# A change to a kernel

A Trainium2 kernel in Tile for eight cores. Each change is traced through the code before it is run; then its result is given, and at the end why.

## The inputs

From the reference program:

~~~python
D_MODEL = 1024
BATCH = 1
SEQ = 512
DEPTH = 2
EPS = 1e-6
HG_HEADS = 4
HG_HEAD_DIM = 128
HG_DIM = HG_HEADS * HG_HEAD_DIM
GLA_HEADS = 4
GLA_DK = 64
GLA_DV = 128
GLA_KDIM = GLA_HEADS * GLA_DK
GLA_VDIM = GLA_HEADS * GLA_DV
GLA_RANK = 16
GLA_TAU = 16.0
LA_CHUNK = 64
NSA_HEADS = 8
NSA_KV_GROUPS = 2
NSA_REP = NSA_HEADS // NSA_KV_GROUPS
NSA_DH = 64
NSA_DIM = NSA_HEADS * NSA_DH
NSA_KV_DIM = NSA_KV_GROUPS * NSA_DH
CMP_STRIDE = 16
CMP_BLK = 2 * CMP_STRIDE
CMP_HID = 128
SLC_BLK = 64
N_SEL = 16
WIN = 512
Q_BLOCK = 128
ROPE_THETA = 500000.0
ROT_DIM = NSA_DH // 4
N_BRANCH = 3
FF_DIM = ((8 * D_MODEL // 3 + 255) // 256) * 256
IN_SPLITS = (HG_DIM, HG_DIM, HG_DIM, HG_DIM,
             GLA_KDIM, GLA_KDIM, GLA_VDIM, GLA_RANK, GLA_VDIM,
             NSA_DIM, NSA_KV_DIM, NSA_KV_DIM, NSA_KV_DIM, NSA_KV_DIM, NSA_KV_DIM, NSA_KV_DIM,
             3 * NSA_HEADS,
             N_BRANCH * D_MODEL)
IN_COLS = sum(IN_SPLITS)
_drawn_inputs = setup_float32
def setup_float32(seed: int = 0) -> dict:
    key = jax.random.key(0)
    k = jax.random.split(key, 24)
    L, D = DEPTH, D_MODEL
    def nrm(kk, shape, scale):
        return jax.random.normal(kk, shape, jnp.float32) * scale
    def gain(kk, shape):
        return 1.0 + 0.02 * jax.random.normal(kk, shape, jnp.float32)
    return {
        'x': nrm(k[0], (BATCH, SEQ, D), 1.0),
        'norm1_g': gain(k[1], (L, D)),
        'w_in': nrm(k[2], (L, D, IN_COLS), D ** -0.5),
        'hg_lb': nrm(k[3], (L, HG_DIM), 0.5),
        'hg_norm_g': gain(k[4], (L, HG_DIM)),
        'gla_w2': nrm(k[5], (L, GLA_RANK, GLA_KDIM), GLA_RANK ** -0.5),
        'gla_b': nrm(k[6], (L, GLA_KDIM), 0.1),
        'gla_norm_g': gain(k[7], (L, GLA_VDIM)),
        'cmp_pos_k': nrm(k[8], (L, CMP_BLK, NSA_DH), 0.1),
        'cmp_pos_v': nrm(k[9], (L, CMP_BLK, NSA_DH), 0.1),
        'cmp_w1_k': nrm(k[10], (L, CMP_BLK * NSA_DH, CMP_HID), (CMP_BLK * NSA_DH) ** -0.5),
        'cmp_w2_k': nrm(k[11], (L, CMP_HID, NSA_DH), CMP_HID ** -0.5),
        'cmp_w1_v': nrm(k[12], (L, CMP_BLK * NSA_DH, CMP_HID), (CMP_BLK * NSA_DH) ** -0.5),
        'cmp_w2_v': nrm(k[13], (L, CMP_HID, NSA_DH), CMP_HID ** -0.5),
        'w_br_hg': nrm(k[14], (L, HG_DIM, D), HG_DIM ** -0.5),
        'w_br_gla': nrm(k[15], (L, GLA_VDIM, D), GLA_VDIM ** -0.5),
        'w_br_nsa': nrm(k[16], (L, NSA_DIM, D), NSA_DIM ** -0.5),
        'w_out': nrm(k[17], (L, D, D), D ** -0.5),
        'norm2_g': gain(k[18], (L, D)),
        'w_ffn_gate': nrm(k[19], (L, D, FF_DIM), D ** -0.5),
        'w_ffn_up': nrm(k[20], (L, D, FF_DIM), D ** -0.5),
        'w_ffn_down': nrm(k[21], (L, FF_DIM, D), FF_DIM ** -0.5),
        'final_norm_g': gain(k[22], (D,)),
    }
def setup_float32(seed=0):
    import zlib
    import numpy as np
    out = dict(_drawn_inputs(seed))
    spreads = {}
    factors = {'hg_lb': 4.117,
     'hg_norm_g': 6.099,
     'gla_norm_g': 6.003,
     'cmp_pos_k': 45.945,
     'norm2_g': 2.836,
     'final_norm_g': 7.965,
     'cmp_pos_v': 5.005,
     'cmp_w1_k': 2.78,
     'cmp_w2_k': 2.839}
    for name, (base, spread) in spreads.items():
        noise = np.random.default_rng([zlib.crc32(name.encode()), seed]).standard_normal(out[name].shape)
        drawn = base * np.exp(spread * noise) if base else spread * noise
        out[name] = __import__('jax').numpy.asarray(drawn.astype(out[name].dtype))
    for name, factor in factors.items():
        out[name] = (out[name] * factor).astype(out[name].dtype)
    return out
def setup_inputs():
    return {k: jnp.asarray(v).astype(jnp.bfloat16) for k, v in setup_float32(0).items()}
~~~

## The kernel

This version passes the check below. Parts that the changes do not touch are left out, as marked.

~~~python
import heapq
import numpy as np
import ml_dtypes
import concourse.bass as bass
import concourse.tile as tile
from concourse import mybir
F32 = mybir.dt.float32
BF = mybir.dt.bfloat16
I32 = mybir.dt.int32
ACT = mybir.ActivationFunctionType
ALU = mybir.AluOpType
AX = mybir.AxisListType
EPS = 1e-6
NEG = -1e30
ALL8 = ("core_a", "core_b", "hbm")
GROUPS = [list(range(8))]
def input_shard_spec():
    return {
        "w_br_hg": (None, None, ALL8),
        "w_br_gla": (None, None, ALL8),
        "w_br_nsa": (None, None, ALL8),
        "w_out": (None, ALL8, None),
        "w_ffn_gate": (None, None, ALL8),
        "w_ffn_up": (None, None, ALL8),
        "w_ffn_down": (None, ALL8, None),
    }
LEVELS = [128, 64, 32, 16, 8, 4]
MASKED = [64, 32, 16, 8, 4]
def _constants():
# ... lines 30 to 35 left out
    t = np.arange(128)
    c["mts"] = np.where(t[None, :] <= t[:, None], 0.0, NEG)
    c["mst"] = np.where(t[:, None] <= t[None, :], 0.0, NEG)
    n = np.arange(32)
    tt = np.arange(512)
    ok = (16 * n[None, :] + 31 <= tt[:, None]) & (n[None, :] < 31)
    cm = np.where(ok, 0.0, NEG)
    c["cm"] = cm.reshape(4, 128, 32).transpose(1, 0, 2).reshape(128, 128)
    cmt = np.zeros((128, 512))
    cmt[:32] = cm.T
    c["cmt"] = cmt
    inv = 500000.0 ** (-np.arange(0, 16, 2, dtype=np.float64) / 16)
    ang = tt[None, :] * inv[:, None]
    C = np.ones((64, 512))
    S = np.zeros((64, 512))
# ... lines 51 to 53 left out
    S[8:16] = np.sin(ang)
    c["rcs"] = np.concatenate([np.concatenate([C, C]), np.concatenate([S, S])], 1)
    P = np.zeros((64, 64))
    for d in range(8):
        P[d + 8, d] = 1.0
        P[d, d + 8] = 1.0
    E = np.eye(64)
    z = np.zeros((64, 64))
    c["pp1"] = np.block([[P, z], [z, P]])
    c["ee"] = np.concatenate([np.concatenate([E, E], 1) * 0.125, np.concatenate([E, E], 1)])
    c["ek"] = np.concatenate([np.zeros((64, 128)), np.concatenate([E, E], 1)])
    c["ev"] = np.concatenate([np.concatenate([E, E], 1), np.zeros((64, 128))])
    s_ = t[:, None]
    t_ = t[None, :]
    for L in MASKED:
        c[f"lv{L}"] = ((s_ // (2 * L) == t_ // (2 * L)) & (s_ % (2 * L) < L) & (t_ % (2 * L) >= L)) * 1.0
    c["lv0"] = ((s_ // 4 == t_ // 4) & (s_ <= t_)) * 1.0
    off = {}
    cols = []
    pos = 0
    for k, v in c.items():
        off[k] = (pos, v.shape[1])
        pos += v.shape[1]
        cols.append(v)
    big = np.concatenate(cols, 1).astype(bf)
    fl = np.zeros((8, 128, 8), np.float32)
    p = np.arange(128)
    for r in range(8):
        hg = 1.0 if r < 4 else 0.0
        fl[r, :, 0] = hg
        fl[r, :, 1] = 0.5 * hg
        fl[r, :, 2] = 0.5 if r < 4 else np.where(p < 64, 0.125, 0.0)
        fl[r, :, 3] = 1.0 - hg
        fl[r, :, 4] = -hg
        fl[r, :, 5] = -1.0 if r < 4 else -1.0 / 16
        fl[r, :, 6] = 1.0 if r < 4 else 1.0 / 16
        fl[r, :, 7] = -20.0 if r < 4 else -40.0
    valid = np.ones((128, 4), np.float32)
    valid[:31, 0] = 0.0
    return big, off, fl, valid
def _span(ap):
    name = None
    if isinstance(ap, _View):
        name, ap = ap.tile.uid, ap.at
    dims = [(int(s), int(n)) for s, n in ap.ap]
    ps, pn = dims[0]
    size = {F32: 4, I32: 4, BF: 2}[ap.dtype]
    p0, lo = divmod(int(ap.offset), ps)
    hi = lo + sum(s * (n - 1) for s, n in dims[1:]) + 1
    return name or ap.tensor.name, p0, p0 + pn, lo * size, hi * size
class _Bank:
    def __init__(self, uid):
        self.uid, self.nodes, self.bank = uid, [], None
class _View:
    space = "PSUM"
    def __init__(self, tile, ap, ops):
        self.tile, self.at, self.ops = tile, ap, ops
    def _with(self, name, *a, **k):
        return _View(self.tile, getattr(self.at, name)(*a, **k), self.ops + ((name, a, k),))
    def __getitem__(self, key):
        return self._with("__getitem__", key)
    def rearrange(self, *a, **k):
        return self._with("rearrange", *a, **k)
    def bitcast(self, *a):
        return self._with("bitcast", *a)
    def unsqueeze(self, *a):
        return self._with("unsqueeze", *a)
    def to_broadcast(self, *a):
        return self._with("to_broadcast", *a)
    @property
    def shape(self):
        return self.at.shape
    @property
    def dtype(self):
        return self.at.dtype
    def resolve(self):
        ap = self.tile.bank
        for name, a, k in self.ops:
            ap = getattr(ap, name)(*a, **k)
        return ap
def _resolve(v):
    return v.resolve() if isinstance(v, _View) else v
def _cols(ap):
    n = 1
    for d in ap.shape[1:]:
        n *= int(d)
    return n
class _Node:
    __slots__ = ("eng", "emit", "dur", "lat", "preds", "succs", "table", "rank", "est", "left", "idx", "opens", "tiles")
class _Program:
    ENG = ("PE", "DVE", "ACT", "POOL", "SP", "COLL")
    def __init__(self):
        self.nodes = []
        self.acc = {}
    def add(self, eng, emit, reads, writes, dur, lat=0.15, table=None, after=()):
        n = _Node()
        n.eng, n.emit, n.dur, n.lat, n.table = eng, emit, dur, lat, table
        n.idx = len(self.nodes)
        n.preds = {}
        n.succs = []
        n.opens, n.tiles = None, []
        for ap in list(reads) + list(writes):
            if isinstance(ap, _View) and ap.tile not in n.tiles:
                n.tiles.append(ap.tile)
                if not ap.tile.nodes:
                    assert n.opens is None
                    n.opens = ap.tile
                ap.tile.nodes.append(n)
        for a in after:
            n.preds[a.idx] = True
        for w, aps in ((False, reads), (True, writes)):
            for ap in aps:
                name, p0, p1, lo, hi = _span(ap)
                if w and eng == "PE":
                    self._touch(n, name, True, 0, 128, 0, 2048, "PE")
                self._touch(n, name, w, p0, p1, lo, hi, None)
        for w, aps in ((False, reads), (True, writes)):
            for ap in aps:
                name, p0, p1, lo, hi = _span(ap)
                log = self.acc.setdefault(name, [])
                if w:
                    log[:] = [x for x in log if not (p0 <= x[2] and x[3] <= p1 and lo <= x[4] and x[5] <= hi) or (eng == "PE") != (x[6] == "PE")]
                log.append((n.idx, w, p0, p1, lo, hi, eng))
        self.nodes.append(n)
        return n
    def _touch(self, n, name, w, p0, p1, lo, hi, only):
        for i, xw, a, b, c, d, e in self.acc.get(name, ()):
            if i == n.idx or not (w or xw) or a >= p1 or p0 >= b or c >= hi or lo >= d:
                continue
            if only is not None and not (xw and e == only):
                continue
            raw = xw and not w
            n.preds[i] = n.preds.get(i, False) or raw or only is None
# ... lines 187 to 192 left out
        def gap(a, b):
            if a.eng == b.eng:
                return 0.0 if a.eng in ("PE", "SP") else 0.06
            return a.lat
# ... lines 197 to 208 left out
        def start(n):
            return n.est if n.opens is None else max(n.est, banks[0][0])
# ... lines 211 to 250 left out
class _Engine:
    def __init__(self, prog, real, name):
        self.prog, self.real, self.name = prog, real, name
    def __getattr__(self, op):
        def call(*args, **kw):
            vals = list(args) + list(kw.values())
            aps = [v for v in vals if isinstance(v, _View) or (hasattr(v, "ap") and hasattr(v, "tensor"))]
            out = kw.get("out", args[0] if args else None)
            reads = [a for a in aps if a is not out and a.space != "DRAM" and "DRAM" not in str(a.space)]
            f = getattr(self.real, op)
            tab = None
            if self.name == "ACT" and len(args) > 2 and args[2] in (ACT.Exp, ACT.Tanh):
                tab = ("exp", "ln") if args[2] == ACT.Exp else ("exp",)
            return self.prog.add(self.name, lambda: f(*map(_resolve, args), **{k: _resolve(v) for k, v in kw.items()}), reads, [out], self.cost(op, out, reads, args, kw), table=tab)
        return call
# ... lines 266 to 285 left out
class _Pool:
    def __init__(self, real, bufs):
        self.real, self.bufs = real, bufs
        self.count, self.phys = {}, {}
    def tile(self, shape, dtype, name, tag=None):
        tag = tag or name
        k = self.count.get(tag, 0)
        self.count[tag] = k + 1
        slot = (tag, k % self.bufs)
        if slot not in self.phys:
            self.phys[slot] = (self.real.tile(shape, dtype, name=f"{tag}_{slot[1]}", tag=f"{tag}_{slot[1]}"), list(shape), dtype)
        t, sh, dt_ = self.phys[slot]
        assert sh == list(shape) and dt_ == dtype, (tag, sh, shape)
        return t[:]
class _Psum:
    def __init__(self, prog):
        self.prog, self.count = prog, 0
    def tile(self, shape, dtype, name, tag=None):
        self.count += 1
        v = _View(_Bank(f"{name}_psum{self.count}"), self.prog.banks[0], ())[:, :]
        if dtype != F32:
            v = v.bitcast(dtype)
        n = 1
        for d in shape[1:]:
            n *= d
        v = v[0:shape[0], 0:n]
        if len(shape) == 3:
            v = v.rearrange("p (a b) -> p a b", b=shape[2])
        elif len(shape) == 4:
            v = v.rearrange("p (a b c) -> p a b c", b=shape[2], c=shape[3])
        return v
class _Shim:
    def __init__(self, nc, prog):
        self.tensor = _Engine(prog, nc.tensor, "PE")
        self.vector = _Engine(prog, nc.vector, "DVE")
        self.scalar = _Engine(prog, nc.scalar, "ACT")
        self.gpsimd = _Engine(prog, nc.gpsimd, "POOL")
def kernel(tc, ins, outs):
    nc = tc.nc
    out = outs[0]
    big_np, off, fl_np, valid_np = _constants()
    NB = big_np.shape[1]
    big_d = nc.inline_tensor(big_np, name="kc_big")
    fl_d = nc.inline_tensor(fl_np, name="kc_flags")
    valid_d = nc.inline_tensor(valid_np, name="kc_valid")
    pid = nc.sync.partition_id()
    def sn(v, mx):
        v = tc.nc.s_assert_within(v, 0, mx, skip_runtime_bounds_check_because="a fixed function of the core index, which is below 8")
        return tc.nc.sync.snap(v)
# ... lines 335 to 344 left out
    oM = sn(pid * 128 + 4904, 5800)
    hd128 = sn(hd * 128, 384)
    hd64 = sn(hd * 64, 192)
    prog = _Program()
    real = nc
    nc = _Shim(real, prog)
    def dma(out, in_, queue="SP", after=(), write=True, link=None):
        ap = out if write else in_
        eng = real.sync if queue == "SP" else real.scalar
        run = int(ap.ap[-1][1]) * 2
        size = _cols(ap) * int(ap.shape[0]) * 2
        t = size / (330e3 if run >= 512 else 180e3)
        def emit():
            i = eng.dma_start(out=out, in_=in_)
            if link is not None:
                link(i)
            return i
        return prog.add(queue, emit, [] if write else [ap], [ap] if write else [], t + 0.05 if queue == "SP" else 0.1, lat=2.0, after=after)
    import contextlib
    es = contextlib.ExitStack()
    with es:
# ... lines 366 to 372 left out
        prog.banks = [bank_pool.tile([128, 512], F32, name=f"bank{i}") for i in range(8)]
        pj = tl = sc = ac = _Psum(prog)
        xin = cp.tile([64, 1024], BF, name="xin")
        for hf in range(2):
            dma(out=xin[hf * 32:(hf + 1) * 32, :], in_=ins["x"][0][bass.ds(sn(pid * 32 + 256 * hf, 480), 32), :])
        big = cp.tile([128, NB], BF, name="big")
        nid = off["mts"][0]
        dma(out=big[:, 0:nid], in_=big_d[:, 0:nid])
        def K(n):
            o, w = off[n]
            return big[:, o:o + w]
        vec = cp.tile([64, 128], BF, name="vec")
        nc.vector.memset(vec[:], 0.0)
        vec2 = cp.tile([32, 128], BF, name="vec2")
        nc.vector.memset(vec2[:], 0.0)
        import functools
        q = functools.partial(dma, queue="ACT")
        q(out=vec[0:16, :], in_=ins["norm1_g"].rearrange("l (a p) -> (l a) p", p=128))
        q(out=vec[16:32, :], in_=ins["norm2_g"].rearrange("l (a p) -> (l a) p", p=128))
        q(out=vec[32:40, :], in_=ins["final_norm_g"].rearrange("(a p) -> a p", p=128))
        q = dma
        fl = cp.tile([128, 8], F32, name="fl")
        q(out=fl[:], in_=fl_d[bass.ds(pid, 1)].rearrange("o p f -> (o p) f"))
        q(out=vec2[0:2, :], in_=ins["hg_lb"][:, bass.ds(hd128, 128)])
        q(out=vec2[2:4, :], in_=ins["hg_norm_g"][:, bass.ds(hd128, 128)])
        q(out=vec2[4:6, :], in_=ins["gla_norm_g"][:, bass.ds(hd128, 128)])
        q(out=vec2[6:8, 0:64], in_=ins["gla_b"][:, bass.ds(hd64, 64)])
        valid = cp.tile([128, 4], F32, name="valid")
        dma(queue="ACT", out=valid[:], in_=valid_d[:, :])
        pos = cp.tile([64, 128], BF, name="pos")
        for l in range(2):
            for kv, nm in enumerate(("cmp_pos_k", "cmp_pos_v")):
                dma(queue="ACT", out=pos[(l * 2 + kv) * 16:(l * 2 + kv + 1) * 16, :],
                                    in_=ins[nm][l].rearrange("(a b) d -> a (b d)", b=2))
        big_rest = [False]
        epsc = cp.tile([128, 1], F32, name="epsc")
        nc.vector.memset(epsc[:], EPS)
        chain = {}
        def ld(out_ap, in_ap, l):
            def link(i):
                prev = chain.get("gate") if l == 0 else chain.get("last")
                if prev is not None:
                    tc.add_manual_dep(i.ins, prev.ins.name, mybir.DependencyInfo(mybir.DependencyClass.Sync, mybir.DependencyReason.DATA), reason="one bulk load at a time")
                chain["last"] = i
            chain["node"] = dma(out_ap, in_ap, link=link, after=[chain["gate_node"]] if l == 0 and "gate_node" in chain else [chain["node"]] if l == 1 else ())
        def cols(l, W, nm, parts, width, pool=None):
            win = ins["w_in"][l].rearrange("(a p) c -> p a c", p=128)
            t = (pool or wi).tile([128, 8, width], BF, name=f"{nm}{l}", tag=nm)
            pos_ = 0
            for o, n in parts:
                src = win[:, :, o:o + n] if isinstance(o, int) else win[:, :, bass.ds(o, n)]
                ld(t[:, :, pos_:pos_ + n], src, l)
                pos_ += n
            W[nm] = t
        def load_in(l, W):
            cols(l, W, "t3", [(oK + 128, 64), (3072, 16)], 80)
            cols(l, W, "B", [(oB, 128)], 128)
            w2 = wi.tile([80, 128], BF, name=f"gw2_{l}", tag="gw2")
            nc.vector.memset(w2[:], 0.0)
            dma(out=w2[64:80, 0:64], in_=ins["gla_w2"][l][:, bass.ds(hd64, 64)])
            nc.vector.tensor_scalar(w2[64:80, :], w2[64:80, :], fl[64:80, 3:4], None, ALU.mult)
            W["gw2"] = w2
            cols(l, W, "t2", [(oQ, 64), (oK, 64)], 128)
            cols(l, W, "t1", [(oK + 256, 64), (oK + 512, 64)], 128)
        def load_in_rest(l, W):
            if not big_rest[0]:
                big_rest[0] = True
                ld(big[:, nid:], big_d[:, nid:], l)
            cols(l, W, "tm", [(oV, 128), (oK + 384, 64), (oK + 640, 64), (oN, 3)], 259)
            cols(l, W, "A", [(oA, 128)], 128)
        def load_late(l, W):
            for kv, s in enumerate("kv"):
                t = wp.tile([128, 16, 128], BF, name=f"w1{s}{l}", tag="w1" + s)
                ld(t[:], ins["cmp_w1_" + s][l].rearrange("(a p) h -> p a h", p=128), l)
                W["w1" + s] = t
                t2 = wp.tile([128, 64], BF, name=f"w2{s}{l}", tag="w2" + s)
                dma(out=t2[:], in_=ins["cmp_w2_" + s][l])
                W["w2" + s] = t2
            cols(l, W, "og", [(oG, 128)], 128, wp)
            cols(l, W, "mg", [(oM, 128), (oM + 1024, 128), (oM + 2048, 128)], 384, wp)
        def load_mid(l, W):
            for nm in ("hg", "gla"):
                t = wp.tile([128, 4, 128], BF, name=f"br{nm}{l}", tag="br" + nm)
                ld(t[:], ins["w_br_" + nm][l].rearrange("(a p) c -> p a c", p=128), l)
                W[nm] = t
            t = wp.tile([64, 8, 128], BF, name=f"brnsa{l}", tag="brnsa")
            ld(t[:], ins["w_br_nsa"][l].rearrange("(a p) c -> p a c", p=64), l)
            W["nsa"] = t
            t = wp.tile([128, 1024], BF, name=f"wout{l}", tag="wout")
            ld(t[:], ins["w_out"][l], l)
            W["wout"] = t
        def load_ffn(l, W):
            for nm in ("gate", "up"):
                t = wp.tile([128, 8, 352], BF, name=f"ff{nm}{l}", tag="ff" + nm)
                ld(t[:], ins["w_ffn_" + nm][l].rearrange("(a p) c -> p a c", p=128), l)
                W[nm] = t
            t = wp.tile([128, 3, 1024], BF, name=f"ffdown{l}", tag="ffdown")
            ld(t[:, 0:2, :], ins["w_ffn_down"][l][0:256].rearrange("(a p) c -> p a c", p=128), l)
            ld(t[0:96, 2, :], ins["w_ffn_down"][l][256:352], l)
            W["down"] = t
        WS = [{}, {}]
        load_in(0, WS[0])
        px = pj.tile([128, 8, 64], BF, name="px", tag="pj")
        for a in range(8):
            nc.tensor.transpose(px[:, a, :], xin[:, a * 128:(a + 1) * 128], K("ident")[0:64, 0:64])
        xT = [ap_.tile([128, 8, 32], F32, name=f"xT{i}") for i in range(2)]
        for i in range(2):
            nc.vector.tensor_copy(xT[i][:], px[:, :, i * 32:(i + 1) * 32])
        pv = pj.tile([128, 64], BF, name="pv", tag="pj")
        nc.tensor.transpose(pv[:], vec[:], K("ident")[0:64, 0:64])
        vt = cp.tile([128, 64], F32, name="vt")
        nc.vector.tensor_copy(vt[:, 0:40], pv[:, 0:40])
        def rsqrt(dst, src, shape, tag):
            x = wk.tile(shape, F32, name="nwx", tag=tag + "x")
            nc.vector.tensor_scalar(x[:], src, EPS, None, ALU.add)
            i = wk.tile(shape, I32, name="nwi", tag=tag + "i")
            nc.vector.tensor_scalar(i[:], x[:].bitcast(I32), 1, None, ALU.logical_shift_right)
            nc.vector.tensor_scalar(dst.bitcast(I32), i[:], -1, 0x5f3759df, ALU.mult, ALU.add)
            u = wk.tile(shape, F32, name="nwu", tag=tag + "u")
            for _ in range(2):
                nc.vector.tensor_tensor(u[:], dst, dst, ALU.mult)
                nc.vector.scalar_tensor_tensor(u[:], u[:], -0.5, x[:], ALU.mult, ALU.mult)
                nc.vector.scalar_tensor_tensor(dst, u[:], 1.5, dst, ALU.add, ALU.mult)
        def norm_own(hf, gcol, dst):
            x = xT[hf]
            sq = wk.tile([128, 8, 32], BF, name="sq", tag=f"nsq{hf}")
            nc.scalar.activation(sq[:], x[:], ACT.Square)
            ps = tl.tile([128, 32], F32, name="nps", tag="tl")
            for a in range(8):
                nc.tensor.matmul(ps[:], lhsT=K("o1024"), rhs=sq[:, a, :], start=a == 0, stop=a == 7)
            xg = wk.tile([128, 8, 32], F32, name="xg", tag=f"nxg{hf}")
            nc.vector.tensor_tensor(xg[:], x[:], vt[:, gcol:gcol + 8].unsqueeze(2).to_broadcast([128, 8, 32]), ALU.mult)
            rs = wk.tile([128, 32], F32, name="nrs", tag=f"nrs{hf}")
            rsqrt(rs[:], ps[:], [128, 32], f"nw{hf}")
            for d_, x_ in dst(xg):
                nc.vector.tensor_tensor(d_, x_, rs[:].unsqueeze(1).to_broadcast([128, x_.shape[1], 32]), ALU.mult)
        def exchange(hf, src, dst, gate=False, **pat):
            def emit():
                with tc.collective(replica_groups=GROUPS, shared_outs=[dst], sems=1, stream=hf) as cc:
                    inc = cc.remote_dma_broadcast_einops(dst, src, remote_sem=cc.sems[0], **pat)
                    if gate:
                        chain["gate"] = cc.last_trigger
                    cc.wait_inc(cc.sems[0], inc, acquire=[dst])
            size = _cols(dst) * int(dst.shape[0]) * 2
            return prog.add("COLL", emit, [src], [dst], size / 360e3 + 0.05, lat=1.3)
        def gather(hf, src, dst, pat="R p f -> S p R f", gate=False):
            return exchange(hf, src, dst, gate, repeat=pat)
        hs = {}
        def S_norm(hf, gcol, nm, gate=False):
            own = wk.tile([128, 8, 32], BF, name="hown", tag=f"hown{hf}")
            norm_own(hf, gcol, lambda xg: [(own[:], xg[:])])
            h = ap_.tile([128, 8, 8, 32], BF, name="hT", tag=f"{nm}{hf}")
            chain["gnode"] = gather(hf, own[:], h[:], "R p a t -> S p a R t", gate)
            hs[nm, hf] = h[:].rearrange("p a r t -> p a (r t)")
        def reduce_scatter(hf, parts, scale):
            send = ap_.tile([128, 8, 256], BF, name="send", tag=f"send{hf}")
            sv = send[:].rearrange("p s (a t) -> p a s t", a=8)
            for j in range(4):
                ps = parts(j)
                nc.scalar.mul(sv[:, 2 * j:2 * j + 2], ps[:].rearrange("p a (s t) -> p a s t", s=8), scale)
            recv = ap_.tile([128, 8, 256], BF, name="recv", tag=f"recv{hf}")
            exchange(hf, send[:], recv[:], rearrange="R p S f -> S p R f")
            ps = tl.tile([128, 256], F32, name="rps", tag="tl")
            for r in range(8):
                nc.tensor.matmul(ps[:], lhsT=K("ident"), rhs=recv[:, r, :], start=r == 0, stop=r == 7)
            nc.vector.tensor_tensor(xT[hf][:], xT[hf][:], ps[:].rearrange("p (a t) -> p a t", a=8), ALU.add)
        def proj2(h, items, pool=pj):
            ps = pool.tile([128, 2, 256], F32, name="proj", tag="tl" if pool is tl else "pj")
            for x_, (wt, c0, M) in enumerate(items):
                for a in range(8):
                    nc.tensor.matmul(ps[0:M, x_, :], lhsT=wt[:, a, c0:c0 + M], rhs=h[:, a, :], start=a == 0, stop=a == 7)
            return ps
        S_norm(0, 0, "h1")
        S_norm(1, 0, "h1", gate=True)
        chain["gate_node"] = chain["gnode"]
        load_in_rest(0, WS[0])
        load_late(0, WS[0])
        load_mid(0, WS[0])
        load_ffn(0, WS[0])
        pv2 = sc.tile([128, 64], BF, name="pv2", tag="sc")
        nc.tensor.transpose(pv2[:], pos[:], K("ident")[0:64, 0:64])
        pv3 = sc.tile([128, 32], BF, name="pv3", tag="sc")
        nc.tensor.transpose(pv3[:], vec2[:], K("ident")[0:32, 0:32])
        nc.vector.tensor_copy(vt[:, 40:64], pv3[:, 0:24])
        post = cp.tile([128, 64], BF, name="post")
        nc.vector.tensor_copy(post[:], pv2[:])
        dv = cp.tile([128, 16], F32, name="dv")
        tmp = cp.tile([128, 4], F32, name="dvt")
# ... lines 561 to 574 left out
        nb = cp.tile([128, 512], F32, name="nb")
        kk = cp.tile([128, 512], BF, name="kk")
        k1 = cp.tile([128, 512], BF, name="k1")
        kvcd = cp.tile([128, 2, 512], BF, name="kvcd")
        vv = cp.tile([128, 4, 128], BF, name="vv")
        va = cp.tile([128, 2, 4, 65], BF, name="va")
        nc.gpsimd.memset(va[:, :, :, 64:65], 1.0)
        hb = cp.tile([128, 2, 32], BF, name="hb")
        nc.gpsimd.memset(hb[:], 0.0)
        kcm = cp.tile([64, 32], BF, name="kcm")
        vcas = [cp.tile([16, 65], BF, name="vca0"), cp.tile([32, 65], BF, name="vca1")]
        for t in vcas:
            nc.gpsimd.memset(t[:, 64:65], 1.0)
        zl = cp.tile([128, 128], BF, name="zl")
        nc.gpsimd.memset(zl[:], 0.0)
        cb = cp.tile([128, 2, 2], F32, name="cb")
# ... lines 591 to 593 left out
        def S_mix(l, hf):
            W = WS[l]
# ... lines 596 to 598 left out
            SH = [128, 256]
            pb3 = proj2(h, [(W["t3"], 0, 80), (W["B"], 0, 128)])
            x3 = wk2.tile([80, 256], BF, name="x3", tag="x3")
            nc.scalar.copy(x3[:], pb3[0:80, 0, :])
            bsb = wk2.tile(SH, F32, name="bsb", tag="bsb")
            nc.scalar.copy(bsb[:], pb3[:, 1, :])
            p12 = proj2(h, [(W["t2"], 0, 128), (W["t1"], 0, 128)])
            x12 = wk.tile([128, 2, 256], BF, name="x12", tag="x12")
            nc.scalar.copy(x12[:], p12[:])
            pl = sc.tile(SH, F32, name="pl", tag="sc")
            nc.tensor.matmul(pl[:], lhsT=W["gw2"][64:80, :], rhs=x3[64:80, :], start=True, stop=True)
            z = wk.tile(SH, F32, name="z", tag="z")
            nc.vector.scalar_tensor_tensor(z[:], bsb[:], fl[:, 0:1], pl[:], ALU.mult, ALU.add)
            nc.vector.tensor_scalar(z[:], z[:], dv[:, 6 + l:7 + l], -320.0, ALU.add, ALU.max)
            z2 = wk.tile(SH, F32, name="z2", tag="z2")
            nc.vector.tensor_scalar(z2[:], z[:], fl[:, 7:8], None, ALU.max)
            e = wk.tile(SH, F32, name="e", tag="e")
            nl = wk.tile(SH, F32, name="nl", tag="nl")
            l1 = wk.tile(SH, F32, name="l1", tag="l1")
            def logs(e=e, z2=z2, nl=nl, l1=l1):
                real.scalar.preload_act_table_set("natural_log_exp_and_others")
                real.scalar.activation(e[:], z2[:], ACT.Exp, scale=-1.0)
                real.scalar.activation(nl[:], e[:], ACT.Ln, bias=1.0)
                if l == 1:
                    real.scalar.activation(l1[:], e[:], ACT.Ln, scale=dv[:, 0:1], bias=1.0)
# ... lines 624 to 628 left out
            f_ = wk.tile(SH, F32, name="f_", tag="f_")
# ... lines 630 to 633 left out
            pp_ = sc.tile([128, 2, 256], F32, name="pp_", tag="sc")
# ... lines 635 to 637 left out
            rt1 = wk.tile([128, 2, 256], BF, name="rt1", tag="rt1")
            rt2 = wk.tile([128, 2, 256], BF, name="rt2", tag="rt2")
            nc.vector.tensor_tensor(rt1[:], x12[:], rc, ALU.mult)
            nc.vector.tensor_tensor(rt2[:], pp_[:], rs_, ALU.mult)
            x2r = wk2.tile(SH, BF, name="x2r", tag="x2r")
            nc.vector.tensor_tensor(x2r[:], rt1[:, 0, :], rt2[:, 0, :], ALU.add)
            nc.vector.tensor_tensor(k1[:, sl], rt1[:, 1, :], rt2[:, 1, :], ALU.add)
            pq = sc.tile(SH, F32, name="pq", tag="sc")
            nc.tensor.matmul(pq[:], lhsT=K("ee")[0:64, :], rhs=x2r[0:64, :], start=True, stop=True)
            qd = wk2.tile(SH, BF, name="qd", tag="qd")
            nc.scalar.copy(qd[:], pq[:])
            pc = sc.tile([128, 2, 256], F32, name="pc", tag="sc")
# ... lines 650 to 655 left out
            pA = pj.tile(SH, F32, name="pA", tag="pj")
            for a in range(8):
                nc.tensor.matmul(pA[:], lhsT=W["A"][:, a, :], rhs=h[:, a, :], start=a == 0, stop=a == 7)
            th = wk.tile(SH, BF, name="th", tag="th")
            nc.scalar.activation(th[:], pA[:], ACT.Tanh, scale=fl[:, 1:2])
            qq = wk2.tile(SH, BF, name="qq", tag="qq")
            nc.vector.scalar_tensor_tensor(qq[:], th[:], 1.0, pA[:], ALU.add, ALU.mult)
            N = nb[:, sl]
            Q = qq[:]
            Kk = kk[:, sl]
            D = wk.tile([128, 7, 256], F32, name="D", tag="D")
            E = wk.tile([128, 7, 256], BF, name="E", tag="E")
            G = wk.tile([128, 8, 256], BF, name="G", tag="G")
            def halves(t, L):
                v = t.rearrange("p (b h l) -> p b h l", h=2, l=L)
                return v[:, :, 0, :], v[:, :, 1, :]
            Nb = N.rearrange("p (b l) -> p b l", l=4)
            nc.vector.tensor_tensor(D[:, 6, :].rearrange("p (b l) -> p b l", l=4), Nb, Nb[:, :, 1:2].to_broadcast([128, 64, 4]), ALU.subtract)
            for li in range(5, -1, -1):
                L = LEVELS[li]
# ... lines 676 to 680 left out
            Ep = wk.tile(SH, BF, name="Ep", tag="Ep")
# ... lines 682 to 686 left out
            for li in range(5, -1, -1):
                L = LEVELS[li]
# ... lines 689 to 693 left out
            gt = wk2.tile([128, 2, 3], F32, name="gt", tag="gt")
            for i in range(2):
                ps = pj.tile([128, 259], F32, name="ptm", tag="pj")
# ... lines 697 to 701 left out
            mx = wk2.tile([128, 3, 2], F32, name="mx", tag="mx")
            dm = wk.tile([128, 3, 2, 128], BF, name="dm", tag="dm")
            def diag(br):
                for i in range(2):
                    nc.vector.tensor_scalar(dm[:, br, i, :], K("ident"), mx[:, br, i:i + 1], -1.0, ALU.mult, ALU.mult)
            pts = [None, None, None]
            for br in (1, 2):
                lo = (br - 1) * 64
                ps = None
                for i in range(2):
                    g = 2 * hf + i
                    n = (g + 1) * 128
                    if hf == 1 or i == 0:
                        ps = sc.tile([128, 512], F32, name="s1", tag="sc")
# ... lines 716 to 722 left out
            for br in (1, 2):
# ... lines 724 to 726 left out
                def piece(ps, c0, j):
                    i0 = max(j - 2 * hf, 0)
                    n = 256 - 128 * i0
                    nc.tensor.matmul(ps[:, c0:c0 + n], lhsT=k1[lo:lo + 64, j * 128:(j + 1) * 128], rhs=qd[lo:lo + 64, i0 * 128:256], start=True, stop=False)
                    if j >= 2 * hf:
                        nc.tensor.matmul(ps[:, c0:c0 + 128], lhsT=K("ident"), rhs=K("mst"), start=False, stop=False)
                    nc.tensor.matmul(ps[:, c0:c0 + n], lhsT=K("ones"), rhs=dmb[:, i0 * 128:256], start=False, stop=True)
                    return i0
                banks = [[2 * hf, 2 * hf + 1]] if hf == 0 else [[0, 1], [2, 3]]
                for bk, js in enumerate(banks):
                    ps = sc.tile([128, 512], F32, name="st", tag="sc")
                    pt = wk.tile([128, 512], BF, name="pt", tag=f"pt{br}{bk}")
# ... lines 739 to 747 left out
            oT = ac.tile(SH, F32, name="oT", tag="oT")
            nc.tensor.matmul(oT[:], lhsT=zl[:], rhs=Kk, start=True, stop=False)
            if hf == 1:
                rb = wk.tile([128, 2], F32, name="rb", tag="rb")
                nc.vector.tensor_scalar(rb[:, 0:1], nb[:, 255:256], fl[:, 5:6], None, ALU.mult)
                nc.vector.tensor_scalar(rb[:, 1:2], nb[:, 255:256], fl[:, 6:7], None, ALU.mult)
                E2 = wk.tile([128, 2, 256], BF, name="E2", tag="E2")
                nc.scalar.activation(E2[:, 0, :], nb[:, 0:256], ACT.Exp, scale=fl[:, 6:7], bias=rb[:, 0:1])
                nc.scalar.activation(E2[:, 1, :], nb[:, 256:512], ACT.Exp, scale=fl[:, 5:6], bias=rb[:, 1:2])
                G2 = wk.tile([128, 2, 256], BF, name="G2", tag="G2")
                nc.vector.tensor_tensor(G2[:, 0, :], kk[:, 0:256], E2[:, 0, :], ALU.mult)
                nc.vector.tensor_tensor(G2[:, 1, :], Q, E2[:, 1, :], ALU.mult)
                ps = sc.tile([128, 2, 256], F32, name="gs2", tag="sc")
                for i in range(2):
                    nc.tensor.matmul(ps[:, i, :], lhsT=G2[:, 0, i * 128:(i + 1) * 128], rhs=G2[:, 1, :], start=True, stop=True)
                s2 = wk.tile([128, 2, 256], BF, name="s2", tag="s2")
# ... lines 764 to 766 left out
            for pr in (2, 1, 0):
                ps = sc.tile([128, 2, 2, 128], F32, name="gs", tag="sc")
# ... lines 769 to 773 left out
                sT = wk2.tile([128, 2, 2, 128], BF, name="sT", tag="sT")
# ... lines 775 to 779 left out
            ps = sc.tile([128, 128], F32, name="gs1", tag="sc")
            nc.tensor.matmul(ps[:], lhsT=G[:, 0, 0:128], rhs=G[:, 0, 128:256], start=True, stop=True)
            s1 = wk2.tile([128, 128], BF, name="s1t", tag="s1t")
# ... lines 783 to 788 left out
            if hf == 0:
                pb = sc.tile([128, 2], F32, name="pb", tag="sc")
# ... lines 791 to 795 left out
            ph = sc.tile([128, 2, 16], F32, name="ph", tag="sc")
# ... lines 797 to 800 left out
            hx = wk.tile([128, 2, nn], F32, name="hx", tag=f"hx{hf}")
            nc.vector.tensor_tensor(hx[:], ph[:, :, 0:nn], cb[:, l, :].unsqueeze(2).to_broadcast([128, 2, nn]), ALU.add)
            h3 = wk.tile([128, 2, nn], F32, name="h3", tag=f"h3{hf}")
# ... lines 804 to 809 left out
            pk = sc.tile([64, 32], F32, name="pk", tag="sc")
            nc.tensor.matmul(pk[:, w0:wc], lhsT=W["w2k"][:], rhs=hb[:, 0, w0:wc], start=True, stop=True)
            nc.scalar.mul(kcm[:, w0:wc], pk[:, w0:wc], 0.5)
            pk2 = sc.tile([32, 64], F32, name="pk2", tag="sc")
# ... lines 814 to 816 left out
            ps = sc.tile([128, 2, wc], F32, name="s0", tag="sc")
# ... lines 818 to 823 left out
            ps = sc.tile([32, 256], F32, name="st0", tag="sc")
# ... lines 825 to 827 left out
            ptc = wk2.tile([32, 256], BF, name="ptc", tag="ptc")
            nc.scalar.activation(ptc[0:wc, :], ps[0:wc, :], ACT.Exp)
            po = ac.tile([128, 3, 2, 65], F32, name="po", tag="po")
# ... lines 831 to 837 left out
            wts = wk2.tile([128, 3, 2], F32, name="wts", tag="wts")
# ... lines 839 to 842 left out
            ob = wk.tile([128, 3, 2, 64], F32, name="ob", tag="ob")
            nc.vector.tensor_tensor(ob[:], po[:, :, :, 0:64], wts[:].unsqueeze(3).to_broadcast([128, 3, 2, 64]), ALU.mult)
            nc.vector.tensor_tensor(ob[:, 0], ob[:, 0], ob[:, 1], ALU.add)
            on = wk2.tile([128, 2, 64], BF, name="on", tag="on")
            nc.vector.tensor_tensor(on[:], ob[:, 0], ob[:, 2], ALU.add)
            pty = sc.tile([64, 256], BF, name="pty", tag="sc")
            for i in range(2):
                nc.tensor.transpose(pty[:, i * 128:(i + 1) * 128], on[:, i, :], K("ident"))
            yn = wk2.tile([64, 256], BF, name="yn", tag="yn")
            nc.scalar.mul(yn[:], pty[:], 0.5)
            ynall = ap_.tile([64, 8, 256], BF, name="ynall", tag=f"ynall{hf}")
# ... lines 854 to 857 left out
            tg = wk2.tile([128, 2, 256], BF, name="tg", tag="tg")
            nc.scalar.activation(tg[:], pom[:], ACT.Tanh, scale=0.5)
            og = wk2.tile(SH, F32, name="og", tag="og")
            nc.vector.scalar_tensor_tensor(og[:], tg[:, 0, :], 1.0, pom[:, 0, :], ALU.add, ALU.mult)
            pm = proj2(h, [(W["mg"], 0, 128), (W["mg"], 128, 128)])
            mth = wk2.tile([128, 2, 256], BF, name="mth", tag="mth")
            nc.scalar.activation(mth[:], pm[:], ACT.Tanh, scale=0.5)
            gath["t", hf] = (mth, tg)
            osq = wk2.tile(SH, BF, name="osq", tag="osq")
            nc.scalar.activation(osq[:], oT[:], ACT.Square)
            ps = sc.tile([128, 2], F32, name="oss", tag="sc")
            for i in range(2):
                nc.tensor.matmul(ps[:, i:i + 1], lhsT=osq[:, i * 128:(i + 1) * 128], rhs=K("o128")[:, 0:1], start=True, stop=True)
            rn = wk2.tile([128, 2], F32, name="rn", tag="rn")
            rsqrt(rn[:], ps[:], [128, 2], "hn")
            dr = wk2.tile([128, 2, 128], BF, name="dr", tag="dr")
            for i in range(2):
                nc.vector.tensor_scalar(dr[:, i, :], K("ident"), rn[:, i:i + 1], None, ALU.mult)
            ps = sc.tile(SH, F32, name="orb", tag="sc")
            nc.tensor.matmul(ps[:], lhsT=K("ones"), rhs=dr[:].rearrange("p i t -> p (i t)"), start=True, stop=True)
            nc.vector.scalar_tensor_tensor(og[:], og[:], dv[:, 3 + l:4 + l], ps[:], ALU.mult, ALU.mult)
            yl = wk2.tile(SH, BF, name="yl", tag="yl")
            nc.vector.tensor_tensor(yl[:], og[:], oT[:], ALU.mult)
            ylall = ap_.tile([128, 8, 256], BF, name="ylall", tag=f"ylall{hf}")
            gather(hf, yl[:], ylall[:])
            gath["l", hf] = ylall
        def S_merge(l, hf):
            W = WS[l]
            mth, tg = gath["t", hf]
            psn = tl.tile([128, 256], F32, name="pbn", tag="tl")
            for r in range(8):
                nc.tensor.matmul(psn[:], lhsT=W["nsa"][:, r, :], rhs=gath["n", hf][:, r, :], start=r == 0, stop=r == 7)
            m2 = wk.tile([128, 256], BF, name="m2", tag="m2")
            nc.vector.scalar_tensor_tensor(m2[:], tg[:, 1, :], 1.0, psn[:], ALU.add, ALU.mult)
            ps = tl.tile([128, 2, 256], F32, name="pbr", tag="tl")
# ... lines 893 to 895 left out
            mm = wk.tile([128, 2, 256], BF, name="mm", tag="mm")
            nc.vector.scalar_tensor_tensor(mm[:], mth[:], 1.0, ps[:], ALU.add, ALU.mult)
            nc.vector.tensor_tensor(m2[:], m2[:], mm[:, 0, :], ALU.add)
            mT = wk.tile([128, 256], BF, name="mT", tag="mT")
            nc.vector.tensor_tensor(mT[:], m2[:], mm[:, 1, :], ALU.add)
            def part(j):
                ps = tl.tile([128, 2, 256], F32, name="pout", tag="tl")
                for x_ in range(2):
                    a = 2 * j + x_
                    nc.tensor.matmul(ps[:, x_, :], lhsT=W["wout"][:, a * 128:(a + 1) * 128], rhs=mT[:], start=True, stop=True)
                return ps
            reduce_scatter(hf, part, 0.5)
        def S_ffn(l, hf):
            W = WS[l]
            h = hs["h2", hf]
            hid = wk2.tile([128, 3, 256], BF, name="hid", tag="hid")
            for f in range(3):
                m = 128 if f < 2 else 96
                ps = proj2(h, [(W["gate"], f * 128, m), (W["up"], f * 128, m)], tl)
                sg = wk2.tile([128, 256], BF, name="sg", tag="sg")
                nc.scalar.activation(sg[0:m, :], ps[0:m, 0, :], ACT.Tanh, scale=0.5)
                sf = wk2.tile([128, 256], F32, name="sf", tag="sf")
# ... lines 918 to 920 left out
            def part(j):
                ps = tl.tile([128, 2, 256], F32, name="pdn", tag="tl")
                for x_ in range(2):
                    a = 2 * j + x_
                    for f in range(3):
                        m = 128 if f < 2 else 96
                        nc.tensor.matmul(ps[:, x_, :], lhsT=W["down"][0:m, f, a * 128:(a + 1) * 128], rhs=hid[0:m, f, :], start=f == 0, stop=f == 2)
                return ps
            reduce_scatter(hf, part, 0.5)
        def S_out(hf):
            fin = wk.tile([128, 2, 32, 4], BF, name="fin", tag=f"fin{hf}")
            norm_own(hf, 32, lambda xg: [(fin[:, g].rearrange("p t a -> p a t"), xg[:].rearrange("p (a g) t -> p g a t", g=2)[:, g]) for g in range(2)])
            pf = tl.tile([128, 2, 128], BF, name="pf", tag="tl")
            for g in range(2):
                nc.tensor.transpose(pf[:, g, :], fin[:, g].rearrange("p t a -> p (t a)"), K("ident"))
            fo = ap_.tile([128, 256], BF, name="fo", tag=f"fo{hf}")
            nc.scalar.copy(fo[:], pf[:].rearrange("p g d -> p (g d)"))
            allo = ap_.tile([128, 8, 256], BF, name="allo", tag=f"recv{hf}")
            gather(hf, fo[:], allo[:])
            dma(out[0][hf * 256:(hf + 1) * 256].rearrange("(r t) (a f) -> (t a) r f", t=32, a=4), allo[:], write=False)
        def tail(l, hf):
            S_merge(l, hf)
            yield
            S_norm(hf, 16 + l * 8, "h2")
            yield
            yield from S_ffn(l, hf)
            yield
            if l == 0:
                S_norm(hf, 8, "h1")
            else:
                S_out(hf)
        def play(g):
            for _ in g:
                pass
# ... lines 955 to 968 left out
        ET = mybir.EngineType
# ... lines 970 to 973 left out
~~~

## The check

Each version is built for the chip and then run in the instruction-level simulator with its race detector on. The run must end, and the outputs must be finite and agree with the reference within bounds. A version can fail by a data race, a semaphore race, a deadlock, NaN or inf, wrong values, a read of memory that it has not written, or a refusal by the build. The simulator fills memory that was never written with NaN and refuses most reads of bytes that still belong to an earlier tile. Tile gives a tile its slot at its first write; tiles of one tag take their slots in the order in which the code first writes them, while other ready work may be reordered; a deadlock over slots is found when the kernel is built.

## Change 1, to the kernel above

~~~diff
--- before.py
+++ after.py
@@ -33,17 +33,7 @@
     c["ones"] = np.ones((128, 128))
     c["o128"] = np.full((128, 128), 1.0 / 128)
     c["o1024"] = np.full((128, 128), 1.0 / 1024)
-    t = np.arange(128)
-    c["mts"] = np.where(t[None, :] <= t[:, None], 0.0, NEG)
-    c["mst"] = np.where(t[:, None] <= t[None, :], 0.0, NEG)
-    n = np.arange(32)
     tt = np.arange(512)
-    ok = (16 * n[None, :] + 31 <= tt[:, None]) & (n[None, :] < 31)
-    cm = np.where(ok, 0.0, NEG)
-    c["cm"] = cm.reshape(4, 128, 32).transpose(1, 0, 2).reshape(128, 128)
-    cmt = np.zeros((128, 512))
-    cmt[:32] = cm.T
-    c["cmt"] = cmt
     inv = 500000.0 ** (-np.arange(0, 16, 2, dtype=np.float64) / 16)
     ang = tt[None, :] * inv[:, None]
     C = np.ones((64, 512))
@@ -63,6 +53,16 @@
     c["ee"] = np.concatenate([np.concatenate([E, E], 1) * 0.125, np.concatenate([E, E], 1)])
     c["ek"] = np.concatenate([np.zeros((64, 128)), np.concatenate([E, E], 1)])
     c["ev"] = np.concatenate([np.concatenate([E, E], 1), np.zeros((64, 128))])
+    t = np.arange(128)
+    c["mts"] = np.where(t[None, :] <= t[:, None], 0.0, NEG)
+    c["mst"] = np.where(t[:, None] <= t[None, :], 0.0, NEG)
+    n = np.arange(32)
+    ok = (16 * n[None, :] + 31 <= tt[:, None]) & (n[None, :] < 31)
+    cm = np.where(ok, 0.0, NEG)
+    c["cm"] = cm.reshape(4, 128, 32).transpose(1, 0, 2).reshape(128, 128)
+    cmt = np.zeros((128, 512))
+    cmt[:32] = cm.T
+    c["cmt"] = cmt
     s_ = t[:, None]
     t_ = t[None, :]
     for L in MASKED:
@@ -145,11 +145,14 @@
     def __init__(self):
         self.nodes = []
         self.acc = {}
+        self.next_after = []
     def add(self, eng, emit, reads, writes, dur, lat=0.15, table=None, after=()):
         n = _Node()
         n.eng, n.emit, n.dur, n.lat, n.table = eng, emit, dur, lat, table
         n.idx = len(self.nodes)
         n.preds = {}
+        after = list(after) + self.next_after
+        self.next_after = []
         n.succs = []
         n.opens, n.tiles = None, []
         for ap in list(reads) + list(writes):
@@ -373,10 +376,11 @@
         prog.banks = [bank_pool.tile([128, 512], F32, name=f"bank{i}") for i in range(8)]
         pj = tl = sc = ac = _Psum(prog)
         xin = cp.tile([64, 1024], BF, name="xin")
-        for hf in range(2):
-            dma(out=xin[hf * 32:(hf + 1) * 32, :], in_=ins["x"][0][bass.ds(sn(pid * 32 + 256 * hf, 480), 32), :])
+        dma(xin[:].rearrange("(h t) d -> h t d", h=2),
+            ins["x"][0].rearrange("(h r t) d -> r h t d", h=2, r=8)[bass.ds(pid, 1)].rearrange("o h t d -> (o h) t d"))
         big = cp.tile([128, NB], BF, name="big")
-        nid = off["mts"][0]
+        nid = off["rcs"][0]
+        nro = off["mts"][0]
         dma(out=big[:, 0:nid], in_=big_d[:, 0:nid])
         def K(n):
             o, w = off[n]
@@ -389,7 +393,7 @@
         q = functools.partial(dma, queue="ACT")
         q(out=vec[0:16, :], in_=ins["norm1_g"].rearrange("l (a p) -> (l a) p", p=128))
         q(out=vec[16:32, :], in_=ins["norm2_g"].rearrange("l (a p) -> (l a) p", p=128))
-        q(out=vec[32:40, :], in_=ins["final_norm_g"].rearrange("(a p) -> a p", p=128))
+        late = q(out=vec[32:40, :], in_=ins["final_norm_g"].rearrange("(a p) -> a p", p=128))
         q = dma
         fl = cp.tile([128, 8], F32, name="fl")
         q(out=fl[:], in_=fl_d[bass.ds(pid, 1)].rearrange("o p f -> (o p) f"))
@@ -398,11 +402,11 @@
         q(out=vec2[4:6, :], in_=ins["gla_norm_g"][:, bass.ds(hd128, 128)])
         q(out=vec2[6:8, 0:64], in_=ins["gla_b"][:, bass.ds(hd64, 64)])
         valid = cp.tile([128, 4], F32, name="valid")
-        dma(queue="ACT", out=valid[:], in_=valid_d[:, :])
+        dma(queue="ACT", after=[late], out=valid[:], in_=valid_d[:, :])
         pos = cp.tile([64, 128], BF, name="pos")
         for l in range(2):
             for kv, nm in enumerate(("cmp_pos_k", "cmp_pos_v")):
-                dma(queue="ACT", out=pos[(l * 2 + kv) * 16:(l * 2 + kv + 1) * 16, :],
+                dma(queue="ACT", after=[late], out=pos[(l * 2 + kv) * 16:(l * 2 + kv + 1) * 16, :],
                                     in_=ins[nm][l].rearrange("(a b) d -> a (b d)", b=2))
         big_rest = [False]
         epsc = cp.tile([128, 1], F32, name="epsc")
@@ -432,18 +436,21 @@
             dma(out=w2[64:80, 0:64], in_=ins["gla_w2"][l][:, bass.ds(hd64, 64)])
             nc.vector.tensor_scalar(w2[64:80, :], w2[64:80, :], fl[64:80, 3:4], None, ALU.mult)
             W["gw2"] = w2
+            if l == 0:
+                ld(big[:, nid:nro], big_d[:, nid:nro], l)
             cols(l, W, "t2", [(oQ, 64), (oK, 64)], 128)
             cols(l, W, "t1", [(oK + 256, 64), (oK + 512, 64)], 128)
         def load_in_rest(l, W):
             if not big_rest[0]:
                 big_rest[0] = True
-                ld(big[:, nid:], big_d[:, nid:], l)
+                ld(big[:, nro:], big_d[:, nro:], l)
             cols(l, W, "tm", [(oV, 128), (oK + 384, 64), (oK + 640, 64), (oN, 3)], 259)
             cols(l, W, "A", [(oA, 128)], 128)
         def load_late(l, W):
             for kv, s in enumerate("kv"):
                 t = wp.tile([128, 16, 128], BF, name=f"w1{s}{l}", tag="w1" + s)
-                ld(t[:], ins["cmp_w1_" + s][l].rearrange("(a p) h -> p a h", p=128), l)
+                for x_ in range(0, 16, 4):
+                    ld(t[:, x_:x_ + 4, :], ins["cmp_w1_" + s][l][x_ * 128:(x_ + 4) * 128].rearrange("(a p) h -> p a h", p=128), l)
                 W["w1" + s] = t
                 t2 = wp.tile([128, 64], BF, name=f"w2{s}{l}", tag="w2" + s)
                 dma(out=t2[:], in_=ins["cmp_w2_" + s][l])
@@ -476,8 +483,6 @@
         for a in range(8):
             nc.tensor.transpose(px[:, a, :], xin[:, a * 128:(a + 1) * 128], K("ident")[0:64, 0:64])
         xT = [ap_.tile([128, 8, 32], F32, name=f"xT{i}") for i in range(2)]
-        for i in range(2):
-            nc.vector.tensor_copy(xT[i][:], px[:, :, i * 32:(i + 1) * 32])
         pv = pj.tile([128, 64], BF, name="pv", tag="pj")
         nc.tensor.transpose(pv[:], vec[:], K("ident")[0:64, 0:64])
         vt = cp.tile([128, 64], F32, name="vt")
@@ -493,8 +498,8 @@
                 nc.vector.tensor_tensor(u[:], dst, dst, ALU.mult)
                 nc.vector.scalar_tensor_tensor(u[:], u[:], -0.5, x[:], ALU.mult, ALU.mult)
                 nc.vector.scalar_tensor_tensor(dst, u[:], 1.5, dst, ALU.add, ALU.mult)
-        def norm_own(hf, gcol, dst):
-            x = xT[hf]
+        def norm_own(hf, gcol, dst, x=None):
+            x = xT[hf] if x is None else x
             sq = wk.tile([128, 8, 32], BF, name="sq", tag=f"nsq{hf}")
             nc.scalar.activation(sq[:], x[:], ACT.Square)
             ps = tl.tile([128, 32], F32, name="nps", tag="tl")
@@ -518,9 +523,9 @@
         def gather(hf, src, dst, pat="R p f -> S p R f", gate=False):
             return exchange(hf, src, dst, gate, repeat=pat)
         hs = {}
-        def S_norm(hf, gcol, nm, gate=False):
+        def S_norm(hf, gcol, nm, gate=False, x=None):
             own = wk.tile([128, 8, 32], BF, name="hown", tag=f"hown{hf}")
-            norm_own(hf, gcol, lambda xg: [(own[:], xg[:])])
+            norm_own(hf, gcol, lambda xg: [(own[:], xg[:])], x)
             h = ap_.tile([128, 8, 8, 32], BF, name="hT", tag=f"{nm}{hf}")
             chain["gnode"] = gather(hf, own[:], h[:], "R p a t -> S p a R t", gate)
             hs[nm, hf] = h[:].rearrange("p a r t -> p a (r t)")
@@ -542,16 +547,20 @@
                 for a in range(8):
                     nc.tensor.matmul(ps[0:M, x_, :], lhsT=wt[:, a, c0:c0 + M], rhs=h[:, a, :], start=a == 0, stop=a == 7)
             return ps
-        S_norm(0, 0, "h1")
-        S_norm(1, 0, "h1", gate=True)
+        S_norm(0, 0, "h1", x=px[:, :, 0:32])
+        S_norm(1, 0, "h1", gate=True, x=px[:, :, 32:64])
         chain["gate_node"] = chain["gnode"]
+        for i in range(2):
+            nc.vector.tensor_copy(xT[i][:], px[:, :, i * 32:(i + 1) * 32])
         load_in_rest(0, WS[0])
         load_late(0, WS[0])
         load_mid(0, WS[0])
         load_ffn(0, WS[0])
         pv2 = sc.tile([128, 64], BF, name="pv2", tag="sc")
+        prog.next_after = [chain["gnode"]]
         nc.tensor.transpose(pv2[:], pos[:], K("ident")[0:64, 0:64])
         pv3 = sc.tile([128, 32], BF, name="pv3", tag="sc")
+        prog.next_after = [chain["gnode"]]
         nc.tensor.transpose(pv3[:], vec2[:], K("ident")[0:32, 0:32])
         nc.vector.tensor_copy(vt[:, 40:64], pv3[:, 0:24])
         post = cp.tile([128, 64], BF, name="post")
~~~

### Trace

1. Hunks in order.
- `_constants`: `mts`, `mst`, `cm`, `cmt` move behind `ev`; the column order of `big` changes.
- `_Program`: a `next_after` list is added to the next node's `after`.
- `xin`: two DMAs of 32 partitions become one, with a three-dimensional SBUF destination; `nid` is now the start of `rcs`, and `nro` the start of `mts`.
- `late` names the `final_norm_g` DMA; `valid` and `pos` are ordered after it.
- `load_in` at l = 0 loads `big[:, nid:nro]`; `load_in_rest` loads `big[:, nro:]`; `cmp_w1` loads in four pieces.
- The `xT` copies move below both first norms; `norm_own` and `S_norm` take `x`, given as PSUM views of `px`.
- The `pv2` and `pv3` transposes get `next_after`.

2. Constants. Does a moved line use a name not yet set? `ok` uses `tt`, which stays above; `t` and `n` move along with their users; `s_ = t[:, None]` follows the new definition of `t`. Lines 30 to 35 and 51 to 53 are left out. `off` is rebuilt from the dictionary, so `K(n)` follows the new order. The values are unchanged.

3. Coverage of `big`. The writes are `[0:nid]`, `[nid:nro]` and `[nro:]`, which together make NB columns. The first piece holds what precedes `rcs`: `ones`, `o128`, `o1024` and, by the old `nid = off["mts"][0]`, `ident`, which the startup transposes already needed. The second holds `rcs`, `pp1`, `ee`, `ek`, `ev`, recorded in `load_in(0, WS[0])`. The third holds the masks and levels, recorded in `load_in_rest`, which precedes every `S_mix`. Startup reads `K("ident")` and `K("o1024")`, in piece one. The reads of `rcs` and the masks are recorded after their writes, so `_touch` gives them predecessors.

4. The chain for the new load. Could `ld(big[:, nid:nro], ...)` wait for something that waits for it? At that moment `gate_node` is absent, so `after` is empty. At emission `link` may add a wait on `chain["gate"]` if the gate was emitted sooner; the gate's exchange needs `own`, hence `px`, `vt` and `o1024`, none of them in piece two. No cycle forms.

5. `cmp_w1` pieces. For `x_` = 0, 4, 8, 12 the destination is `t[:, x_:x_ + 4, :]` and the source rows are 0:512, 512:1024, 1024:1536, 1536:2048. With `"(a p) h -> p a h"` at p = 128, block a of a piece lands in column x_ + a, as in the whole load. All 16 blocks are written.

6. `late` and `next_after`. The partial returns `dma`'s node, so `after=[late]` indexes an earlier node. `prog.next_after = [chain["gnode"]]` is consumed by the next `prog.add`; `K(...)` and slicing add no node, so that is the transpose itself. `gnode` is then the second half's exchange, recorded earlier. All these edges point backwards in `idx`, so they cannot make a cycle among nodes. The bodies of the ordering code are left out.

7. Norm reading PSUM. `x=px[:, :, 0:32]` is a `_View`; `x[:]` goes through `_View.__getitem__`, shape [128, 8, 32]. ScalarE's `Square` reads bf16 PSUM, which the Trainium skill's PSUM page permits at element-aligned addresses. The DVE multiply has `px` as its one PSUM tensor, with `vt` in SBUF, so the limit of one PSUM input holds. The values match the earlier F32 copy because widening bf16 is exact.

8. Do ACT and DVE collide on the bank of `px`? The banks are real tiles, and Tile serializes any same-bank pair from two engines within a tensor. `px` gathers nodes up to the two copies, so its bank stays held until then; a few other startup tiles fit in the remaining seven banks. `xT[0]` and `xT[1]` are written by the copies recorded before any `reduce_scatter` or later norm reads them. That hunk closes.

9. `xin`, source. `"(h r t) d -> r h t d"` with h = 2, r = 8 gives t = 32. For core pid, half h, row t, the token is 256h + 32·pid + t, the same token as in `pid * 32 + 256 * hf`. Merging `(o h)` joins a count-1 dimension to h; its step is irrelevant to addresses.

10. `xin`, destination. The tile is [64, 1024] bf16, one row being 1024 elements or 2048 bytes. `xin[:].rearrange("(h t) d -> h t d", h=2)` gives [[32768, 2], [1024, 32], [1, 1024]]. Dimension 0 therefore has count 2 and steps 32 rows; the later dimension t steps 1024 elements, a whole partition row. The old form had dimension 0 [1024, 32], one partition a step.

11. Does the chip take partition 32h + t from this? The Trainium skill's DMA page says that an SBUF-side pattern whose non-leading dimension steps whole partitions builds and runs but is mis-addressed: the partition comes from dimension 0 only, and later steps run within that partition's row. Read so, h = 0 writes partition 0 and h = 1 partition 32. At t = 0 bytes 0 to 2047 of `xin` are written; at t = 1 bytes 2048 to 4095, past its row; at t = 16 bytes 32768 to 34815; at t = 31 bytes 63488 to 65535. Partitions 1 to 31 and 33 to 63 of `xin` get nothing. The exemption the page gives is a destination walked through a DGE shape register; the register here offsets the DRAM source.

12. Could the dimensions be merged before issue? [32768, 2] and [1024, 32] are mergeable into [1024, 64], but the source's h step of 262144 against 32 × 1024 does not merge with its t. No printed line merges the destination alone, so that rescue stays open and is not established.

13. Does the scheduler still order the reads? `_span` takes ps = 32768, pn = 2, so partitions 0 to 2 and bytes 0 to 65536. The read `xin[:, a * 128:(a + 1) * 128]` spans partitions 0 to 64, so the two overlap for each a from 0 to 7 and the predecessor is set. Order is kept, yet order does not fill the missing partitions.

14. Consequence under step 11. The first transpose reads all 64 partitions of `xin`, and 62 were never written. The simulator holds NaN there, and the stray bytes in partitions 0 and 32 belong to other tiles. Either is met at the first use of `xin`, before any norm.

15. Weighing. The constants, load pieces, ordering edges and PSUM norm all close. The one fault is the `xin` destination, whose partition step sits in dimension 1; by the stated rule it would lead first to a read of unwritten memory. A merge of the two dimensions ahead of issue would make the change pass, since nothing else fails. The forecast is an unwritten read or out-of-bounds access, with considerable doubt.

Verdict before the run: it reads memory that it has not written, or goes out of bounds (chance of passing: 45 in 100).

### Result

The version read memory that it had not written, or went out of bounds.

~~~text
concourse.bass_interp.WorkerFailure: Worker process crashed during simulation: 1 (exit code 1), 2 (exit code 1), 4 (exit code 1), 5 (exit code 1), 6 (exit code 1), 7 (exit code 1)
Worker 1 raised ValueError: xin_0_125: access pattern [[32768, 2], [1, 32768]] at element offset 0, with 2-byte elements, spans bytes [0, 65536) of each partition, counted from the tensor's first byte there, but the tensor's bytes there are [0, 2048). On trn2 a run past the end does not wrap into the next partition: it lands on whatever is allocated after the tensor in the same one. Keep the access inside the tensor, or allocate one tensor that covers the whole range
(The other workers' errors are in this exception's `raised`, and on stderr.)
~~~

## Trying a fix

Steps 10 and 11 found this fault. Worker 1's [[32768, 2], [1, 32768]] is the `xin` destination with t and d merged, so [0, 65536) overruns [0, 2048). A repair must step partitions in dimension 0 alone, as one DMA per half does.

~~~diff
--- before.py
+++ after.py
@@ -377,6 +377,6 @@
         pj = tl = sc = ac = _Psum(prog)
         xin = cp.tile([64, 1024], BF, name="xin")
-        dma(xin[:].rearrange("(h t) d -> h t d", h=2),
-            ins["x"][0].rearrange("(h r t) d -> r h t d", h=2, r=8)[bass.ds(pid, 1)].rearrange("o h t d -> (o h) t d"))
+        for hf in range(2):
+            dma(out=xin[hf * 32:(hf + 1) * 32, :], in_=ins["x"][0][bass.ds(sn(pid * 32 + 256 * hf, 480), 32), :])
         big = cp.tile([128, NB], BF, name="big")
         nid = off["rcs"][0]
~~~

Each half now writes 32 partitions by 2048 bytes, so all 64 rows of `xin` are filled with the tokens the transposes expect, and nothing runs past a row. The rest of the change stays. What the crash may have hidden is a fault in the longer life of the bank of `px`, the split loads of `big`, or the new ordering edges; the trace closed these, except for left-out scheduler lines. A pass is likely. Chance of passing: 90 in 100.

The patched version passed the check.

The run confirms that the `xin` destination was the fault and that no second one lay behind it in this check; the patched version was not run on a chip. The patch cures the fault and gives up the folding of the two `xin` loads into one DMA. The other hunks passed together; none was tested alone, so none is proven by itself.

## Why change 1 failed

The deciding rule is on the DMA page of the Trainium skill: an SBUF operand's partition comes from dimension 0 alone. Before the change the slice `xin[hf * 32:(hf + 1) * 32, :]` kept to it, with one row a step in dimension 0. A chip would be harmed too: the page reports, measured on trn2, that such a DMA builds and runs but puts data into unrelated SBUF bytes.

The trace in hindsight. The forecast was right, and by the right cause: steps 10 and 11 decided it. Step 14 is false in "Either is met at the first use of `xin`, before any norm": the message names the DMA's own access pattern, so the write is refused before any transpose reads. Step 15's "would lead first to a read of unwritten memory" is false likewise; the overrunning write comes first. Step 12's doubt is settled: h and t were not merged, so no rescue. Steps 2 and 6 left unprinted lines open, and the verdict did not rest on them. The trace named no second fault; the patched version keeps the other hunks and passed.

To carry over. When a `rearrange` splits the partition axis of a DMA's SBUF side, source or destination, write out the step and count of each dimension: dimension 0 must hold every partition, and the later dimensions must fit in one row's bytes. Only a destination walked through a DGE shape register, as step 11 notes, may step partitions in a later dimension.
